# A change to a kernel

A Trainium2 kernel in raw Bass. Each change is traced through the code before it is run; then its result is given, and at the end why.

## The inputs

From the reference program:

~~~python
D_MODEL = 1024
BATCH = 1
SEQ = 512
DEPTH = 2
GRID_W = 64
D_GROUP = 256
N_GROUPS = 4
D_MIX = N_GROUPS * D_GROUP
HEAD_DIM = 64
CONV_A_WIDTH = 31
CONV_B_WIDTH = 3
SWA_Q_HEADS = D_GROUP // HEAD_DIM
SWA_KV_HEADS = 2
SWA_WINDOW = 128
SWA_BLOCK = 128
NA_HEADS = D_GROUP // HEAD_DIM
NA_KH_MAX = 8
NA_KW = 16
ROPE_THETA = 10000.0
EPS = 1e-6
NEG_INF = -1e30
SPLIT_SIZES = (
    D_GROUP, D_GROUP, D_GROUP,
    D_GROUP, D_GROUP, D_GROUP, D_GROUP,
    SWA_Q_HEADS * HEAD_DIM, SWA_KV_HEADS * HEAD_DIM,
    SWA_KV_HEADS * HEAD_DIM, D_GROUP,
    NA_HEADS * HEAD_DIM, NA_HEADS * HEAD_DIM,
    NA_HEADS * HEAD_DIM, D_GROUP,
)
D_IN = sum(SPLIT_SIZES)
POOL_GROUPS = 4
POOL_GROUP_DIM = D_MODEL // 16
POOL_WIDTH = POOL_GROUPS * POOL_GROUP_DIM
POOL_WINDOWS = (2, 4, 8, 16)
MLA_HEADS = 8
MLA_NOPE_DIM = D_MODEL // 16
MLA_ROPE_DIM = D_MODEL // 32
MLA_V_DIM = D_MODEL // 16
MLA_Q_RANK = 3 * D_MODEL // 8
MLA_KV_RANK = D_MODEL // 4
Q_BLOCK = 128
LRU_HEADS = 4
def setup_inputs(seed=0):
    out = dict(first_inputs(seed))
    for name, value in second_inputs(seed + 1).items():
        if name != "x":
            out[name + "_2"] = value
    return out
def setup_inputs(seed=0):
    import zlib
    import numpy as np
    out = dict(_drawn_inputs(seed))
    spreads = {}
    factors = {'conv_a_b': 4.096,
     'ln_a_g': 3.239,
     'ln_a_b': 8.0,
     'swa_sink': 8.0,
     'na_rpb': 8.0,
     'g_q_2': 8.0,
     'g_kv_2': 6.788,
     'b_lru_a_2': 48.336,
     'b_lru_x_2': 23.309,
     'b_gate_2': 8.0}
    for name, (base, spread) in spreads.items():
        noise = np.random.default_rng([zlib.crc32(name.encode()), seed]).standard_normal(out[name].shape)
        drawn = base * np.exp(spread * noise) if base else spread * noise
        out[name] = __import__('jax').numpy.asarray(drawn.astype(out[name].dtype))
    for name, factor in factors.items():
        out[name] = (out[name] * factor).astype(out[name].dtype)
    return out
~~~

## The kernel

This version passes the check below. Parts that the changes do not touch are left out, as marked.

~~~python
from contextlib import ExitStack
import numpy as np
import concourse.bass as bass
from concourse import mybir
F32 = mybir.dt.float32
F32R = mybir.dt.float32r
ALU = mybir.AluOpType
ACT = mybir.ActivationFunctionType
P = 128
S = 512
D = 1024
KT = D // P
DEPTH = 2
EPS = 1e-6
NEG = -8e30
HD = 64
GRID = 64
CONV_A = 31
PAD_A = CONV_A // 2
# ... lines 20 to 39 left out
GAINS = {"b1": (0, KT), "b2": (2 * KT, 3 * KT), "between": 4 * KT, "last": 5 * KT}
COUNTS = []
class Count:
    def __init__(self, sem, start, segments):
        self.sem, self.start, self.at_, off = sem, start, {}, 0
        for seg, reps, names in segments:
            for k, name in enumerate(names):
                assert (seg, name) not in self.at_, name
                self.at_[seg, name] = (off + k + 1, len(names))
            off += reps * len(names)
        self.total = off
        COUNTS.append(self)
    def at(self, l, name, seg="", i=0):
        k, step = self.at_[seg, name]
        return l * self.total + i * step + (self.start + k)
    def end(self):
        return self.start + DEPTH * self.total
class Own:
    def __init__(self, sem):
        self.sem, self.n, self.recent = sem, 0, []
    def step(self):
        self.n += 1
        self.recent.append((self.sem, self.n))
        return 1
# ... lines 64 to 66 left out
    def event(self, count, l, name, seg="", i=0):
        return self.reach(count.sem, count.at(l, name, seg, i))
    def last(self, behind=0):
        return self.recent[max(0, len(self.recent) - 1 - behind)]
# ... lines 71 to 75 left out
LN_STEP = 8
# ... lines 77 to 82 left out
IN_BANK = (26, CONV_A - 1)
# ... lines 84 to 114 left out
def _build(nc, dram, ctx):
    def sem(name):
        return ctx.enter_context(nc.semaphore(name))
    def sb(name, shape, dt=F32, where=ctx):
        return where.enter_context(nc.sbuf_tensor(name, shape, dt))
# ... lines 120 to 125 left out
    before = ExitStack()
    with before:
        W_raw = sb("W_raw", [P, SLOTS, 2048], F32, before)
    W = (W_hi, sb("W_lo", [P, SLOTS, 2048], F32R))
    PRE = sb("PRE", [P, 2, S])
    TMP = sb("TMP", [P, 2, S])
    ident = sb("ident", [P, P])
# ... lines 133 to 141 stand in the diff
    PARF = sb("PARF", [P, 6 * KT])
    banks = [ctx.enter_context(nc.psum_tensor(f"bank{i}", [P, S], F32)) for i in range(8)]
    G, SC, TB, OB, NB = banks[0:2], banks[2:4], banks[4:6], banks[6], banks[7]
# ... lines 145 to 159 left out
    act_step, dve_step, pool_step = sem("act_step"), sem("dve_step"), sem("pool_step")
    class Block:
        pass
    b1 = Block()
    b1.done = Count(sem("proj_done1"), 1, [("", 1, B1_CHUNKS)])
    split_names = b1_splits()
    b1.hi = Count(sem("split_hi1"), 0, [("", 1, split_names)])
    b1.lo = Count(sem("split_lo1"), 0, [("", 1, b1_splits(True))])
    b1.pre = Count(sem("pre1"), 0, [("", 1, [n for n in b1_splits(lag=1) if n[0] in "my"
                                              or n in ("cq0", "cq1", "ck0")])])
    freed = [c for c in B1_CHUNKS if c[:2] not in ("dq", "dk", "dv", "bc") and c != "ck1"]
    b1.free = Count(sem("proj_free1"), 1, [("", 1, freed)])
    b1.aux = Count(sem("act_aux1"), 0, [("", 1, ["av0", "av1", "dz0", "dz1", "bc0", "bc1", "cz0", "cz1", "bz0", "bz1",
                                                 "ln0", "ln1", "az0", "az1"])])
    steps = [str(i) for i in range(2 * STEPS)]
    b1.sc = Count(sem("scores1"), 0, [("", 1, steps)])
    b1.red = Count(sem("rowmax1"), 0, [("", 1, steps)])
    b1.ex = Count(sem("exp1"), 0, [("", 1, steps)])
    b1.pn = Count(sem("probs1"), 0, [("", 1, steps)])
    b1.tr = Count(sem("transposed1"), 0, [("", 1, steps)])
    b1.pv = Count(sem("attended1"), 1, [("", 1, steps)])
# ... lines 181 to 190 stand in the diff
    b2 = Block()
    lats = ["kv0", "kv1", "q00", "q01", "q2", "kr"]
# ... lines 193 to 201 left out
    b2.done = Count(sem("proj_done2"), 1, [("", 1, lats + pools[:2]), ("h0", 1, pair_chunks),
                                            ("h1", 1, last_pair(pair_chunks)), ("mid", 1, late + gates),
                                            ("m", 3, gates), ("out", 1, outs), ("f0", 1, ups),
                                            ("f", 3, downs + ups), ("f3", 1, downs)])
# ... lines 206 to 213 left out
    b2.hi = Count(sem("split_hi2"), 0, sp)
    b2.lo = Count(sem("split_lo2"), 0, sp)
    qnames = [f"q{jj}{a}" for jj in range(2) for a in range(2)]
    b2.pre = Count(sem("pre2"), 0, [("", 1, ["l3", "l4", "kr"]),
                                     ("h0", 1, qnames[:2] + ["uc0"] + qnames[2:] + ["uc1"]), ("h1", 1, qnames),
                                     ("mid", 1, mid),
                                     ("m", 3, ["b0", "b1"]), ("m3", 1, ["b0", "b1"]),
                                     ("f0", 1, ups), ("f", 3, ups), ("f3", 1, [f"x{n}" for n in range(KT)])])
    heads_free = [f"{n}{jj}{s}" for jj in range(2) for n, s in
                  (("q", 0), ("q", 1), ("g", 0), ("g", 1), ("g", 2), ("g", 3))]
    b2.free = Count(sem("proj_free2"), 1, [("", 1, ["kv0", "kv1", "kr"] + pools[:2]), ("h0", 1, heads_free),
                                            ("h1", 1, last_pair(heads_free)),
                                            ("mid", 1, late + gates), ("m", 3, gates), ("out", 1, outs),
                                            ("f", 3, downs), ("f3", 1, downs)])
    b2.aux = Count(sem("act_aux2"), 2, [("h0", 1, [c for c in pair_chunks if c[0] == "g"]),
                                         ("h1", 1, [c for c in pair_chunks if c[0] == "g" and c not in late]),
                                         ("mid", 1, ["ra0", "rx0", "lt0", "la0", "sq0",
                                                     "ra1", "rx1", "lt1", "la1", "sq1"] + late + ["rt0", "rt1"] + gates),
                                         ("m", 3, gates), ("f0", 1, ups), ("f", 3, ups)])
    ps = [f"{jj}{s}" for jj in range(2) for s in range(4)]
    b2.sc = Count(sem("scores2"), 0, [("h0", 1, ps), ("h1", 1, ps)])
    b2.red = Count(sem("rowmax2"), 1, [("h0", 1, ps), ("h1", 1, ps)])
    b2.ex = Count(sem("exp2"), 0, [("h0", 1, ps), ("h1", 1, ps)])
    b2.pn = Count(sem("probs2"), 0, [("h0", 1, ps), ("h1", 1, ps)])
    b2.tr = Count(sem("transposed2"), 0, [("h0", 1, ps), ("h1", 1, ps)])
    b2.pv = Count(sem("attended2"), 1, [("h0", 1, ps), ("h1", 1, ps)])
    b2.sm = Count(sem("small2"), 0, [("", 1, ["a0", "x0", "a1", "x1", "p0", "p1"])])
    b2.br = Count(sem("branches2"), 1, [("m", 3, ["0", "1"]), ("m3", 1, ["0", "1"])])
    b2.brf = Count(sem("merged2"), 2, [("m", 3, ["0", "1"]), ("m3", 1, ["0", "1"])])
    pairs2 = ["0", "1"]
    b2.vt = Count(sem("values_rows2"), 0, [("h0", 1, pairs2), ("h1", 1, pairs2)])
    b2.vd = Count(sem("values_done2"), 0, [("h0", 1, pairs2), ("h1", 1, pairs2)])
    b2.lru = Count(sem("lru_ready2"), 0, [("", 1, ["c0", "c1"])])
    norms2 = ["n", "kv", "q", "e"]
    b2.acc = Count(sem("norm_acc2"), 0, [("", 1, norms2)])
# ... lines 249 to 260 stand in the diff
        def t1(name, shape, dt=F32):
            return sb(name, shape, dt, m1)
        ACC1 = t1("ACC1", [P, S])
        PT1 = two("PT1", [P, 4, 256], m1)
        AQ, AK, AV = two("AQ", [P, 2, S], m1), two("AK", [P, 2, S], m1), two("AV", [P, 4, 256], m1)
# ... lines 266 to 270 left out
        HA = t1("HA", [P, 2, S + 2 * PAD_A])
        CA = t1("CA", [P, 2, S])
        CBX = t1("CBX", [P, 2 * S + P])
        CB = CBX[:, 0:2 * S].rearrange("p (a n) -> p a n", a=2)
        VT = CBX[:, :].rearrange("p (a n) -> p a n", a=2)
# ... lines 276 to 279 left out
    with m2:
# ... lines 281 to 284 left out
        HB = PAR2[:, P2["b_a"]:P2["b_a"] + 28]
        LS = t2("LS", [P, 16])
        IC = t2("IC", [P, 2, POOLPAD])
        RB2 = t2("RB2", [P, S])
# ... lines 289 to 295 stand in the diff
            PT2 = two("PT2", [P, 4, 256], m2a)
# ... lines 297 to 301 left out
        with m2b:
            L = t2("L", [P, 2, 5, S], F32, m2b)
            UP = t2("UP", [P, 2, S + POOLPAD], F32, m2b)
            SUMS = t2("SUMS", [P, 2, S + POOLPAD], F32, m2b)
    RB = L[:, 0, 0, :]
    RB1 = TMP[:, 1, :]
    block = ctx.enter_context(nc.Block())
    ACC2, ACCG = PR[:, 0, :], PR[:, 1, :]
# ... lines 310 to 320 left out
    def slot_of(b, l, k):
        return unit(b, l, k) % SLOTS
# ... lines 323 to 423 left out
    def by_tiles(pe, slot, src, ready, between={}, out=G):
        last = [None, None]
        for kt in range(KT):
            if kt in between:
                between[kt]()
            ready(kt)
            for c in range(2):
                for a, b in ((0, 0), (0, 1), (1, 0)):
                    last[c] = pe.matmul(out[c][:, :], w_tile(a, slot, kt, c * P, P), src[b][:, kt, :],
# ... lines 433 to 455 stand in the diff
                if reach[q][0] <= n < reach[q][1]:
                    mm = pe.transpose(TB[n // 2][:, (n % 2) * 256 + q * P:(n % 2) * 256 + (q + 1) * P],
                                      probs[:, q, n * P:(n + 1) * P], ident[:, :])
        return mm
    def pe_attend(pe, reach, values, probs):
# ... lines 461 to 463 left out
        for k, (n, qs) in enumerate(blocks):
            lo, hi = qs[0] * P, (qs[-1] + 1) * P
            for a, b in ((0, 0), (0, 1), (1, 0)):
                mm = pe.matmul(OB[:, lo:hi], values(a, n), probs[b][:, n, lo:hi], start=(k == 0 and a == 0 and b == 0),
# ... lines 468 to 507 left out
    def _(pe):
# ... lines 509 to 522 left out
        for l in range(DEPTH):
            RAW, NORMED = operands(l)
# ... lines 525 to 603 left out
            def attend(i):
# ... lines 605 to 611 left out
                if i < STEPS:
                    pair = i // 4
                    for k, (tile, r0, r1, slot, w) in enumerate(near_tiles(i)):
                        to = (slot - (1 if slot else 0)) // 2 * P if w == 1 else 0
                        for a, b in ((0, 0), (0, 1), (1, 0)):
                            mm = pe.matmul(OB[:, to:to + w * P], AV[a][r0:r1, tile, pair * P:(pair + 1) * P],
                                           near(PT1[b], i)[r0:r1, slot * P:(slot + w) * P],
                                           start=(k == 0 and a == 0 and b == 0), stop=(k == 2 and a == 1),
                                           skip_group_check=True)
                    mm.then_inc(b1.pv.sem, 1)
                    return
                pe_attend(pe, b1_reach(i), lambda p, n: AV[p][:, b1_keys(i)[n], 0:P], PT1).then_inc(b1.pv.sem, 1)
            def first_tiles(k, kind):
                def ready(kt):
                    early_tile(unit(1, l, k), kt)
# ... lines 627 to 642 stand in the diff
                mm.then_inc(b1.done.sem, 1)
# ... lines 644 to 651 left out
            for i in range(2 * STEPS):
# ... lines 653 to 663 left out
                for piece in PARTS.get(i, ()):
# ... lines 665 to 672 stand in the diff
                        mm = pe.matmul(NB[:, :], ones[:, :], CA[:, c, :], start=(c == 0), stop=(c == 1))
# ... lines 674 to 680 stand in the diff
            pe.wait_ge(b1.lo.sem, b1.lo.at(l, "yaz1"))
            three(pe, SC[0][:, :], third[:2], begun=True, more=True)
            for c in range(2):
                three(pe, G[c][:, :], chunk_pairs(slot_of(1, l, 14), c, RAW, range(2)), begun=True, more=True)
            pe.wait_ge(b1.lo.sem, b1.lo.at(l, f"y{2 * STEPS - 1}"))
            for c in range(2):
                three(pe, G[c][:, :], chunk_pairs(slot_of(1, l, 14), c, RAW, (LAST_Y,), LAST_Y), begun=True).then_inc(b1.done.sem, 1)
# ... lines 688 to 690 left out
        for l in range(DEPTH):
            if l:
                pe.wait_ge(b2.free.sem, b2.free.at(l, "kv0") - 1)
            else:
                pe.wait_ge(b1.free.sem, b1.free.at(DEPTH - 1, "o21"))
            def latent_tile(kt):
                if kt % 4 == 0:
# ... lines 698 to 706 stand in the diff
                if n < 2:
                    pe.wait_ge(b2.free.sem, b2.free.at(l, f"kv{n}"))
# ... lines 709 to 712 left out
                pairs = chunk_pairs(slot_of(2, l, k), c, H)
                if c == 0:
                    by_halves(G[0], 2, l, k, pairs).then_inc(b2.done.sem, 1)
# ... lines 716 to 730 stand in the diff
                    uk = 4 + 3 * jj
                    ju = unit(2, l, uk) + 6 * j
                    slot = slot_of(2, l, uk)
                    pe.wait_ge(w_lo, low_at(ju - EARLY))
                    def bank(count, name, back=0):
# ... lines 736 to 861 left out
            pe.wait_ge(b2.lo.sem, b2.lo.at(l, "b1", "m", 2))
# ... lines 863 to 865 left out
            pe.wait_ge(b2.lo.sem, b2.lo.at(l, "b1", "m3"))
            for c in range(2):
                three(pe, G[c][:, :], chunk_pairs(slot_of(2, l, 26), c, MRG)[6:], begun=True).then_inc(b2.done.sem, 1)
            for n in range(2, KT):
# ... lines 870 to 873 left out
                three(pe, G[c][:, :], chunk_pairs(slot_of(2, l, k), c, MRG)).then_inc(b2.done.sem, 1)
            def up(first, seg, i, bank_read):
                for n in range(KT):
# ... lines 877 to 887 left out
# ... lines 888 to 894 stand in the diff
# ... lines 895 to 905 left out
                    else:
# ... lines 907 to 920 stand in the diff
# ... lines 921 to 927 left out
        def prep(b, l, k):
# ... lines 929 to 931 left out
            parts = used(n)
            if parts[0].stop == P:
                ends = [t[:, n % SLOTS, :].rearrange("p (k n) -> p k n", n=256)[:, 0:len(parts), 0:P] for t in (W[0], W_raw)]
            else:
                ends = [t[:, n % SLOTS, 0:parts[-1].stop] for t in (W[0], W_raw)]
            nc.scalar.activation(ends[0], ends[1], ACT.Copy).then_inc(w_hi, own.reach(w_hi, n + 1))
# ... lines 938 to 956 stand in the diff
                if sink is not None:
                    act.wait_ge(*own.last(1))
                    nc.scalar.activation(SM[:, 8 + q:9 + q], PAR1[:, sink:sink + 1], ACT.Exp, bias=SM[:,
                                         2 + q:3 + q]) \
                        .then_inc(act_step, own.step())
# ... lines 962 to 966 left out
                else:
                    ins.then_inc(act_step, own.step())
        act.wait_ge(start, 1)
        nc.scalar.activation(EPSC[:, :], ones[:, 0:1], ACT.Copy, scale=EPS).then_inc(act_step, own.step())
# ... lines 971 to 999 left out
        for l in range(DEPTH):
            RAW, NORMED = operands(l)
# ... lines 1002 to 1050 left out
            def merged(name):
                c = int(name[2])
                act.wait_ge(b1.pre.sem, b1.pre.at(l, "y" + name))
# ... lines 1054 to 1060 stand in the diff
                hi(b1, l, f"m{k}", NORMED[0][:, k, :], PRE[:, k % 2, :])
# ... lines 1062 to 1087 left out
            for i in range(2 * STEPS):
# ... lines 1089 to 1119 left out
                if i < STEPS:
                    hi(b1, l, f"y{i}", by_columns(RAW[0][r, 6 + h // 2, :])[:, 32 * half:32 * half + 32],
                       PRE[r, i % 2, 0:256].rearrange("p (c r) -> p c r", r=8))
# ... lines 1123 to 1129 stand in the diff
            else:
# ... lines 1131 to 1134 left out
            for k in range(KT):
# ... lines 1136 to 1139 left out
                if l + 1 < DEPTH:
                    col = GAINS["b1"][l + 1] + k
                    hi(b1, l + 1, f"n{k}", NORMED[0][:, k, :], X[:, k, :], scale=PARF[:, col:col + 1])
                else:
                    hi(b2, 0, f"n{k}", H[0][:, k, :], X[:, k, :], scale=GX[:, k:k + 1])
                    if k == KT - 2:
                        prep(2, 0, 1)
# ... lines 1147 to 1160 stand in the diff
                hi(b2, l, f"l{k}", lat(0, k), PRE[:, k % 2, :])
# ... lines 1162 to 1168 stand in the diff
            hi(b2, l, "kr", K2[0][64:96, 1, :], PRE[64:96, 1, :])
            act.wait_ge(*own.last(1))
            nc.scalar.activation(spare_a[:, :], ones[:, 0:1], ACT.Copy).then_inc(act_step, own.step())
# ... lines 1172 to 1314 left out
            nc.scalar.activation(spare_a[:, :], ones[:, 0:1], ACT.Copy).then_inc(act_step, own.step())
# ... lines 1316 to 1318 left out
            for k in range(KT):
# ... lines 1320 to 1323 left out
                if l + 1 < DEPTH:
# ... lines 1325 to 1331 stand in the diff
        def lo(b, l, name, out, in_, hi_, seg="", i=0, half=False, behind=1):
# ... lines 1333 to 1338 left out
            ins.then_inc(b.lo.sem, own.event(b.lo, l, name, seg, i))
# ... lines 1340 to 1361 stand in the diff
            nc.vector.tensor_scalar(HB[:, 0:28], HB[:, 0:28], 0.5, None, ALU.mult) \
# ... lines 1363 to 1367 left out
        def recurrence(l, n):
# ... lines 1369 to 1394 left out
            else:
# ... lines 1396 to 1399 left out
                nc.vector.tensor_scalar(LS[:, 12:14], LS[:, 10:12], 4.0, None, ALU.mult).then_inc(dve_step, own.step())
# ... lines 1401 to 1427 stand in the diff
            nc.vector.scalar_tensor_tensor(to[1][:, k, :], X[:, k, :], gain, to[0][:, k, :].bitcast(F32),
                                           ALU.mult, ALU.subtract).then_inc(b.lo.sem, own.event(b.lo, l, f"n{k}"))
        def squares(acc, src, first, ready=None):
            dve.wait_ge(*own.last(0))
            nc.vector.tensor_tensor(acc if first else PRE[:, 1, :], src, src, ALU.mult).then_inc(dve_step, own.step())
            if not first:
                dve.wait_ge(*own.last(0))
                ins = nc.vector.tensor_tensor(acc, acc, PRE[:, 1, :], ALU.add)
                if ready:
                    ins.then_inc(ready[0].sem, own.event(ready[0], ready[1], "n"))
                else:
                    ins.then_inc(dve_step, own.step())
        def row_max(b, l, name, reach, masks, scale, exp_scale, seg="", i=0, sink=None, at=(PR, 0)):
# ... lines 1441 to 1475 left out
        between, mix = (PARF[:, g:g + KT] for g in (GAINS["between"], GAINS["b2"][0]))
# ... lines 1477 to 1484 left out
        for k in range(1, KT):
# ... lines 1486 to 1488 left out
            if k == KT - 1:
                ins.then_inc(b1.acc.sem, own.event(b1.acc, 0, "n"))
# ... lines 1491 to 1493 left out
        for l in range(DEPTH):
            dve.wait_ge(par_in, 16 * l + 16)
            dve.wait_ge(*own.last(1))
            nc.vector.tensor_scalar(PAR1[:, P1["conv_a_w"]:P1["conv_a_w"] + 2 * CONV_A], PAR1[:,
# ... lines 1498 to 1507 stand in the diff
            def conv_a(n):
                for _ in range(n):
                    j, c = next(taps)
                    src, w = HA[:, c, j:j + S], par("conv_a_w", c * CONV_A + j)
                    bank_, kept = (OB, NB)[c][:, :], CA[:, c, :]
                    acc, to = bank_ if j <= IN_BANK[c] else kept, bank_ if j < IN_BANK[c] else kept
# ... lines 1514 to 1519 left out
            def bias(h):
# ... lines 1521 to 1629 left out
            for k in range(KT + 1):
                if k < KT:
                    col = GAINS["b1"][l] + k
                    dve.wait_ge(*own.last(0))
                    nc.vector.scalar_tensor_tensor(PRE[:, k % 2, :], X[:, k, :], PARF[:, col:col + 1], NB[:, :],
                                                   ALU.mult, ALU.mult) \
# ... lines 1636 to 1641 stand in the diff
            gate_part("av1", CA[:, 1, :])
            gate_part("au1", HA[:, 1, PAD_A:PAD_A + S])
# ... lines 1644 to 1668 left out
            def norm_step(i, turn):
                if (i, turn) == (LN_STEP + 2, "exp"):
                    dve.wait_ge(b1.ss.sem, b1.ss.at(l, "mean"))
# ... lines 1672 to 1676 left out
                elif (i, turn) == (LN_STEP + 2, "probs"):
                    dve.wait_ge(*own.last(1))
                    nc.vector.tensor_tensor(ACC1[:, :], CA[:, 0, :], CA[:, 0, :], ALU.mult) \
                        .then_inc(dve_step, own.step())
                    square = HA[:, 0, PAD_A:PAD_A + S]
                    dve.wait_ge(*own.last(1))
# ... lines 1683 to 1692 stand in the diff
# ... lines 1693 to 1758 left out
            for k in range(KT):
# ... lines 1760 to 1768 left out
                else:
# ... lines 1770 to 1772 left out
                    if k == 0:
                        nc.vector.tensor_scalar(ACCG, square, gain2, None, ALU.mult).then_inc(dve_step, own.step())
# ... lines 1775 to 1777 left out
                    else:
                        nc.vector.scalar_tensor_tensor(ACCG, square, gain2, ACCG, ALU.mult, ALU.add) \
                            .then_inc(b2.acc.sem, own.event(b2.acc, 0, "n"))
# ... lines 1781 to 1783 left out
        def final_norm():
            for k in range(KT):
                col = GAINS["last"] + k
                dve.wait_ge(*own.last(1))
                nc.vector.scalar_tensor_tensor(X[:, k, :], X[:, k, :], PARF[:, col:col + 1], OB[:, :],
                                               ALU.mult, ALU.mult).then_inc(final.sem, own.event(final, 0, str(k)))
        def norm_between(ks):
            for k in ks:
                col = GAINS["between"] + k
                dve.wait_ge(*own.last(1))
# ... lines 1794 to 1818 stand in the diff
            for n in range(2):
                dve.wait_ge(b2.done.sem, b2.done.at(l, f"kv{n}"))
                dve.wait_ge(*own.last(1))
# ... lines 1822 to 1831 stand in the diff
                nc.vector.tensor_copy(GT[:, 2 + k, :], G[k % 2][:, :]).then_inc(dve_step, own.step())
                dve.wait_ge(*own.last(0))
                nc.vector.scalar_tensor_tensor(lat(1, k), GT[:, 2 + k, :], par("g_lat", k), lat(0, k).bitcast(F32),
                                               ALU.mult, ALU.subtract) \
                    .then_inc(b2.lo.sem, own.event(b2.lo, l, f"l{k}"))
# ... lines 1837 to 1846 stand in the diff
                                               NB[:, :], ALU.mult, ALU.mult) \
                    .then_inc(b2.pre.sem, own.event(b2.pre, l, f"l{k}"))
# ... lines 1849 to 1855 stand in the diff
# ... lines 1856 to 1869 left out
            def receive(name, out, seg):
                dve.wait_ge(b2.done.sem, b2.done.at(l, name, seg))
                dve.wait_ge(*own.last(1))
# ... lines 1873 to 1880 stand in the diff
# ... lines 1881 to 1884 left out
# ... lines 1885 to 1891 stand in the diff
# ... lines 1892 to 1954 left out
                        def at(part):
                            return Y[part][r, bass.ds(2 * j + (2 + jj), 1), half * 256:(half + 1) * 256].rearrange(
                                "p a n -> p (a n)")
# ... lines 1958 to 2039 left out
                nc.vector.tensor_scalar(PRE[:, c, :], SC[c][:, :], par("scale", c), None, ALU.mult) \
# ... lines 2041 to 2068 left out
                    def at(part):
                        return MRG[part][:, bass.ds(tile + c, 1), :].rearrange("p a n -> p (a n)")
# ... lines 2071 to 2076 left out
            for k in range(KT):
# ... lines 2078 to 2089 left out
                if k:
                    dve.wait_ge(*own.last(1))
# ... lines 2092 to 2098 stand in the diff
                for n in range(KT):
# ... lines 2100 to 2104 left out
            def down(seg, i, after=False):
                for n in range(KT):
# ... lines 2107 to 2117 left out
                    if l + 1 == DEPTH and n == KT - 1:
                        dve.wait_ge(*own.last(0))
                        nc.vector.tensor_tensor(PRE[:, 1, :], X[:, n, :], X[:, n, :], ALU.mult) \
                            .then_inc(b2.acc.sem, own.event(b2.acc, l + 1, "n"))
                    else:
                        squares(ACC2, X[:, n, :], n == 0, (b2.acc, l + 1) if n == KT - 1 else None)
                    if l + 1 < DEPTH:
# ... lines 2125 to 2141 stand in the diff
    t = np.arange(S, dtype=f)
# ... lines 2143 to 2155 left out
    parts = []
# ... lines 2157 to 2166 left out
def unit_of(w, col, width=256):
# ... lines 2168 to 2271 left out
~~~

## The check

Each version is built for the chip and then run in the instruction-level simulator with its race detector on. The run must end, and the outputs must be finite and agree with the reference within bounds. A version can fail by a data race, a semaphore race, a deadlock, NaN or inf, wrong values, a read of memory that it has not written, or a refusal by the build. The simulator fills memory that was never written with NaN and refuses most reads of bytes that still belong to an earlier tile. The race detector takes semaphore waits and drains, with what follows from them, as order. Queue order serves between TensorE's matmuls and transposes, except in the row-tile case below; on another engine it does not order a compute instruction's write after an earlier compute instruction's read, whatever the distance. It also counts as data races, when nothing orders them, two engines on one PSUM bank and 32-partition quadrant, reads included; two matmuls from different row tiles of one tiling mode into one bank and quadrant; and two Pool instructions in which different Q7 cores both read or both write the same 16 partitions, the cores being counted from each operand's start partition. A wait on an engine's compute instruction covers its earlier compute instructions. Most reads of SBUF or PSUM bytes last written under another tensor's name are refused, padding included.

## Change 1, to the kernel above

~~~diff
--- before.py
+++ after.py
@@ -133,9 +133,6 @@
     ones = sb("ones", [P, P])
     PR = sb("PR", [P, 2, S])
     SM = sb("SM", [P, 16])
-    NR = sb("NR", [P, 8])
-    MEAN = sb("MEAN", [P, 8])
-    EPA = sb("EPA", [P, 4])
     GX = sb("GX", [P, 2 * KT])
     SPARES = sb("SPARES", [P, 4])
     spare, spare_a, spare_v, EPSC = (SPARES[:, n:n + 1] for n in range(4))
@@ -181,10 +178,7 @@
     norms1 = ["n", "mean", "var"]
     b1.acc = Count(sem("norm_acc1"), 0, [("", 1, norms1)])
     b1.ss = Count(sem("norm_sum1"), 0, [("", 1, norms1)])
-    b1.ms = Count(sem("norm_mean1"), 0, [("", 1, ["n"])])
     b1.rt = Count(sem("norm_root1"), 0, [("", 1, ["n", "var"])])
-    b1.dg = Count(sem("norm_diag1"), 0, [("", 1, ["n", "var"])])
-    b1.bc = Count(sem("norm_spread1"), 0, [("", 1, ["n", "var"])])
     b1.vt = Count(sem("values_rows1"), 0, [("", 1, ["0", "1", "c"])])
     b1.vd = Count(sem("values_done1"), 0, [("", 1, ["0", "1", "c"])])
     b1.layer = Count(sem("layer1"), 1, [("", 1, ["end"])])
@@ -249,12 +243,10 @@
     b2.ss = Count(sem("norm_sum2"), 0, [("", 1, norms2)])
     b2.ms = Count(sem("norm_mean2"), 0, [("", 1, ["n", "kv", "q"])])
     b2.rt = Count(sem("norm_root2"), 0, [("", 1, ["n", "kv", "q"])])
-    b2.dg = Count(sem("norm_diag2"), 0, [("", 1, norms2)])
-    b2.bc = Count(sem("norm_spread2"), 0, [("", 1, norms2)])
     b2.layer = Count(sem("layer2"), 1, [("", 1, ["end"])])
     bf = Block()
-    bf.ss, bf.ms, bf.rt = (Count(sem(f"norm_{n}F"), 0, [("", 1, ["n"])]) for n in ("sum", "mean", "root"))
-    bf.dg, bf.bc = (Count(sem(f"norm_{n}F"), 0, [("", 1, ["between", "n"])]) for n in ("diag", "spread"))
+    bf.ss = Count(sem("norm_sumF"), 0, [("", 1, ["n"])])
+    bf.rt = Count(sem("norm_rootF"), 0, [("", 1, ["between", "n"])])
     final = Count(sem("final"), 0, [("", 1, [str(k) for k in range(KT)])])
     m1 = ExitStack()
     with m1:
@@ -289,7 +281,7 @@
         m2g = ExitStack()
         with m2g:
             GT = t2("GT", [P, 16, S], F32, m2g)
-        QS = GT[:, 15, :]
+        QS, EPA = GT[:, 15, :], GT[:, 7, :]
         MRG = two("MRG", [P, KT, S], m2)
         m2a = ExitStack()
         with m2a:
@@ -433,23 +425,15 @@
                                         start=(kt == 0 and a == 0 and b == 0),
                                         stop=(kt == KT - 1 and a == 1), skip_group_check=True)
         return last
-    def pe_sums(pe, b, l, name, accs, ready=None, last=None):
+    def pe_totals(pe, b, l, name, parts, bank=NB, ready=None):
         count, at = ready or (b.acc, l)
         pe.wait_ge(count.sem, count.at(at, name))
-        for n, acc in enumerate(accs):
-            for t in range(4):
-                mm = pe.matmul(NB[:, 4 * n + t:4 * n + t + 1], acc[:, t * P:(t + 1) * P], ones[:, 0:1],
-                               start=True, stop=n > 0 or last is None, skip_group_check=True)
-                if last is not None and n == 0:
-                    mm = pe.matmul(NB[:, t:t + 1], last[:, t * P:(t + 1) * P], ones[:, 0:1], start=False, stop=True,
-                                   skip_group_check=True)
+        for n, acc in enumerate(parts):
+            to = bank[n] if isinstance(bank, tuple) else bank
+            own_bank = isinstance(bank, tuple)
+            mm = pe.matmul(to[:, :], ones[:, :], acc, start=(own_bank or n == 0),
+                           stop=(own_bank or n == len(parts) - 1), skip_group_check=True)
         mm.then_inc(b.ss.sem, 1)
-    def pe_spread(pe, b, l, name, diagonal=TMP[:, 0, :], bank=NB):
-        pe.wait_ge(b.dg.sem, b.dg.at(l, name))
-        for t in range(4):
-            mm = pe.matmul(bank[:, t * P:(t + 1) * P], ones[:, :], diagonal[:, t * P:(t + 1) * P],
-                           start=True, stop=True, skip_group_check=True)
-        mm.then_inc(b.bc.sem, 1)
     def pe_transposes(pe, reach, probs=PR):
         for n in range(max(reach[0][1], reach[1][1])):
             for q in range(2):
@@ -627,16 +611,17 @@
                     if kind:
                         pe.wait_ge(b1.lo.sem, b1.lo.at(l, f"{kind}{kt}"))
                 return ready
-            norms = (lambda: pe_sums(pe, b1, l, "n", (ACC1,)), lambda: pe_spread(pe, b1, l, "n"))
+            def totals():
+                pe_totals(pe, b1, l, "n", (ACC1[:, :],))
             begin_unit(1, l, 0)
             free_bank(0)
-            for mm in by_tiles(pe, slot_of(1, l, 0), RAW, first_tiles(0, "n"), dict(zip((2, 6), norms)) if l else {}):
+            for mm in by_tiles(pe, slot_of(1, l, 0), RAW, first_tiles(0, "n"), {2: totals} if l else {}):
                 mm.then_inc(b1.done.sem, 1)
             if l:
                 chunk("av1")
                 chunk("au1")
             else:
-                for mm in by_tiles(pe, slot_of(1, l, 1), RAW, first_tiles(1, ""), dict(zip((4, 6), norms)), out=TB):
+                for mm in by_tiles(pe, slot_of(1, l, 1), RAW, first_tiles(1, ""), {4: totals}, out=TB):
                     mm.then_inc(b1.done.sem, 1)
             begin_unit(1, l, 2)
             for mm in by_tiles(pe, slot_of(1, l, 2), NORMED, first_tiles(2, "m"), out=SC):
@@ -665,8 +650,6 @@
                     part(*piece)
                 if i in FILL and i not in PARTS:
                     chunk(FILL[i])
-                if i == LN_STEP + 3:
-                    pe_spread(pe, b1, l, "var")
                 if i == LN_STEP + 1:
                     pe.wait_ge(b1.acc.sem, b1.acc.at(l, "mean"))
                     for c in range(2):
@@ -674,7 +657,7 @@
                     mm.then_inc(b1.ss.sem, 1)
                 attend(i)
                 if i == LN_STEP + 2:
-                    pe_sums(pe, b1, l, "var", (ACC1,), last=HA[:, 0, PAD_A:PAD_A + S])
+                    pe_totals(pe, b1, l, "var", (ACC1[:, :], HA[:, 0, PAD_A:PAD_A + S]))
             begin_unit(1, l, 15)
             third = chunk_pairs(slot_of(1, l, 15), 0, RAW)
             three(pe, SC[0][:, :], third[2:LAST_Y] + third[LAST_Y + 1:], more=True)
@@ -698,9 +681,8 @@
                     pe.wait_ge(w_lo, low_at(unit(2, l, 0) - EARLY, kt < 4))
                 pe.wait_ge(b2.lo.sem, b2.lo.at(l, f"n{kt}"))
             for mm in by_tiles(pe, slot_of(2, l, 0), H, latent_tile,
-                               {2: lambda: pe_sums(pe, b2, l, "n", (ACC2,)),
-                                6: lambda: pe_spread(pe, b2, l, "n", bank=OB)} if l else
-                               {6: lambda: pe_sums(pe, b2, l, "n", (ACC2, ACCG))}):
+                               {2: lambda: pe_totals(pe, b2, l, "n", (ACC2,), OB)} if l else
+                               {6: lambda: pe_totals(pe, b2, l, "n", (ACC2, ACCG), (NB, OB))}):
                 mm.then_inc(b2.done.sem, 1)
             for n, name in enumerate(lats[2:] + pools[:2]):
                 k, c = 1 + n // 2, n % 2
@@ -716,15 +698,9 @@
                 else:
                     three(pe, G[1][:, :], pairs).then_inc(b2.done.sem, 1)
                 if name == "q00":
-                    if not l:
-                        pe_spread(pe, b2, l, "n", bank=OB)
-                        pe_spread(pe, bf, 0, "between", TMP[:, 1, :], TB[0])
-                    pe_sums(pe, b2, l, "kv", (ACC2,))
-                if name == "q01":
-                    pe_spread(pe, b2, l, "kv")
+                    pe_totals(pe, b2, l, "kv", (ACC2,))
                 if name == "lr0":
-                    pe_sums(pe, b2, l, "q", (ACC2,))
-            pe_spread(pe, b2, l, "q")
+                    pe_totals(pe, b2, l, "q", (ACC2,))
             for j in range(2):
                 pe.wait_ge(b2.lo.sem, b2.lo.at(l, "l2"))
                 for jj in range(2):
@@ -888,7 +864,7 @@
                     else:
                         three(pe, G[n % 2][:, :], pairs).then_inc(b2.done.sem, 1)
                     if seg == "f0" and n == 0:
-                        pe_sums(pe, b2, l, "e", (ACC2,))
+                        pe_totals(pe, b2, l, "e", (ACC2,))
             def down(first, seg, i, last_up):
                 for n in range(KT):
                     if n % 2 == 0:
@@ -907,14 +883,12 @@
                         three(pe, G[n % 2][:, :], pairs).then_inc(b2.done.sem, 1)
             pe.wait_ge(b2.lo.sem, b2.lo.at(l, f"e{KT - 2}", "n2"))
             up(30, "f0", 0, lambda n: pe.wait_ge(b2.free.sem, b2.free.at(l, f"o{6 + n}", "out")))
-            pe_spread(pe, b2, l, "e", PR[:, 1, :])
             for f in range(3):
                 down(34 + 8 * f, "f", f, lambda count, n: count.at(l, "u0", "f", f) + (n - KT))
                 up(38 + 8 * f, "f", f,
                    lambda n: pe.wait_ge(b2.free.sem, b2.free.at(l, f"d{6 + n}", "f", f)))
             down(58, "f3", 0, lambda count, n: count.at(l, f"u{n}", "f", 2))
-        pe_sums(pe, bf, 0, "n", (ACC2,), (b2.acc, DEPTH), PRE[:, 1, :])
-        pe_spread(pe, bf, 0, "n", bank=OB)
+        pe_totals(pe, bf, 0, "n", (ACC2, PRE[:, 1, :]), OB, (b2.acc, DEPTH))
     @block.scalar
     def _(act):
         own = Own(act_step)
@@ -938,19 +912,20 @@
         def hi(b, l, name, out, in_, seg="", i=0, **more):
             act.wait_ge(*own.last(1))
             nc.scalar.activation(out, in_, ACT.Copy, **more).then_inc(b.hi.sem, own.event(b.hi, l, name, seg, i))
-        def root(b, l, name, w=4):
+        def root_table():
             act.wait_ge(*own.last(0))
             nc.scalar.activation(spare_a[:, :], ones[:, 0:1], ACT.Sqrt).then_inc(act_step, own.step())
+        def root_of_total(b, l, name, n, bank=NB, out=None):
+            root_table()
+            act.wait_ge(b.ss.sem, b.ss.at(l, name))
+            act.wait_ge(*own.last(1))
+            nc.scalar.activation(bank[:, :] if out is None else out, bank[:, :], ACT.Sqrt, bias=EPSC[:, :], scale=1.0 / n) \
+                .then_inc(b.rt.sem, own.event(b.rt, l, name))
+        def root_of_mean(b, l, name, out):
+            root_table()
             act.wait_ge(b.ms.sem, b.ms.at(l, name))
             act.wait_ge(*own.last(1))
-            nc.scalar.activation(NR[:, 0:w], MEAN[:, 0:w], ACT.Sqrt).then_inc(b.rt.sem, own.event(b.rt, l, name))
-        def root_of_sums(b, l, name, n):
-            act.wait_ge(*own.last(0))
-            nc.scalar.activation(spare_a[:, :], ones[:, 0:1], ACT.Sqrt).then_inc(act_step, own.step())
-            act.wait_ge(b.ss.sem, b.ss.at(l, name))
-            act.wait_ge(*own.last(1))
-            nc.scalar.activation(NR[:, 0:4], NB[:, 0:4], ACT.Sqrt, bias=EPSC[:, :], scale=1.0 / n) \
-                .then_inc(b.rt.sem, own.event(b.rt, l, name))
+            nc.scalar.activation(out, TMP[:, 0, :], ACT.Sqrt).then_inc(b.rt.sem, own.event(b.rt, l, name))
         def exps(b, l, name, reach, scale, sink=None, seg="", i=0, at=(PR, 0)):
             act.wait_ge(b.red.sem, b.red.at(l, name, seg, i))
             for q in range(2):
@@ -1054,7 +1029,7 @@
                 hi(b1, l, "y" + name, RAW[0][:, (2 if name[:2] == "bz" else 0) + c, :], PRE[:, filled(name) % 2, :])
             if l:
                 begin("av0")
-            root(b1, l, "n")
+            root_of_total(b1, l, "n", D)
             begin("av1")
             for k in range(KT):
                 act.wait_ge(b1.pre.sem, b1.pre.at(l, f"m{k}"))
@@ -1123,7 +1098,7 @@
                 else:
                     hi(b1, l, f"y{i}", RAW[0][r, 4 + h // 2, half * 256:(half + 1) * 256], PRE[r, i % 2, 0:256])
                 if i == LN_STEP + 2:
-                    root_of_sums(b1, l, "var", 2 * P)
+                    root_of_total(b1, l, "var", 2 * P)
             act.wait_ge(b1.layer.sem, b1.layer.at(l, "end"))
             if l + 1 < DEPTH:
                 load_b1(l + 1)
@@ -1147,14 +1122,20 @@
         for l in range(DEPTH):
             if l:
                 prep(2, l, 1)
-            root(b2, l, "n", 4 if l else 8)
+            if l:
+                root_of_total(b2, l, "n", D, OB, RB2[:, :])
+            else:
+                root_of_mean(b2, l, "n", RB2[:, :])
+                act.wait_ge(*own.last(1))
+                nc.scalar.activation(NB[:, :], NB[:, :], ACT.Sqrt, bias=EPSC[:, :], scale=1.0 / D) \
+                    .then_inc(bf.rt.sem, own.event(bf.rt, 0, "between"))
             prep(2, l, 2)
             def q_latent(k):
                 act.wait_ge(b2.done.sem, b2.done.at(l, ("q00", "q01", "q2")[k]))
                 col = P2["g_lat"] + k
                 hi(b2, l, f"l{k}", lat(0, k), G[k % 2][:, :], scale=PAR2[:, col:col + 1])
             q_latent(0)
-            root(b2, l, "kv")
+            root_of_mean(b2, l, "kv", NB[:, :])
             prep(2, l, 3)
             for k in (3, 4):
                 act.wait_ge(b2.pre.sem, b2.pre.at(l, f"l{k}"))
@@ -1162,7 +1143,7 @@
             q_latent(1)
             q_latent(2)
             prep(2, l, 4)
-            root(b2, l, "q")
+            root_of_mean(b2, l, "q", NB[:, :])
             act.wait_ge(b2.pre.sem, b2.pre.at(l, "kr"))
             act.wait_ge(*own.last(1))
             nc.scalar.activation(K2[0][64:96, 0, :], PRE[64:96, 1, :], ACT.Copy).then_inc(act_step, own.step())
@@ -1325,7 +1306,7 @@
                     act.wait_ge(b2.pre.sem, b2.pre.at(l, f"x{k}", "f3"))
                     col = GAINS["b2"][l + 1] + k
                     hi(b2, l + 1, f"n{k}", H[0][:, k, :], X[:, k, :], scale=PARF[:, col:col + 1])
-        root(bf, 0, "n")
+        root_of_total(bf, 0, "n", D, OB)
     @block.vector
     def _(dve):
         own = Own(dve_step)
@@ -1340,22 +1321,10 @@
         def mark(count, l, name, seg="", i=0):
             dve.wait_ge(*own.last(0))
             nc.vector.memset(spare_v[:, :], 0.0).then_inc(count.sem, own.event(count, l, name, seg, i))
-        def diagonals(b, l, name, spread=True):
+        def inverse(b, l, name, out, root):
             dve.wait_ge(b.rt.sem, b.rt.at(l, name))
             dve.wait_ge(*own.last(1))
-            nc.vector.reciprocal(NR[:, 0:4], NR[:, 0:4]).then_inc(dve_step, own.step())
-            diagonal(b, l, name, TMP[:, 0, :], 0)
-            if spread:
-                dve.wait_ge(b.bc.sem, b.bc.at(l, name))
-        def diagonal(b, l, name, out, col):
-            for t in range(4):
-                dve.wait_ge(*own.last(1 if t else 0))
-                ins = nc.vector.tensor_scalar(out[:, t * P:(t + 1) * P], ident[:, :], NR[:, col + t:col + t + 1],
-                                              None, ALU.mult)
-                if t == 3:
-                    ins.then_inc(b.dg.sem, own.event(b.dg, l, name))
-                else:
-                    ins.then_inc(dve_step, own.step())
+            nc.vector.reciprocal(out, root).then_inc(dve_step, own.step())
         def layer_params(l):
             dve.wait_ge(par_in, 32 * l + 96)
             dve.wait_ge(*own.last(1))
@@ -1401,27 +1370,17 @@
                 dve.wait_ge(*own.last(1))
                 nc.vector.tensor_scalar(LS[:, 14:16], LS[:, 10:12], -4.0, None, ALU.mult) \
                     .then_inc(ls_ready, own.reach(ls_ready, l + 1))
-        def mean(b, l, name, n=D, eps=None):
+        def mean(b, l, name, n):
             dve.wait_ge(b.ss.sem, b.ss.at(l, name))
             dve.wait_ge(*own.last(1))
-            if eps is None:
-                ins = nc.vector.tensor_scalar(MEAN[:, 0:4], NB[:, 0:4], 1.0 / n, EPS, ALU.mult, ALU.add)
-            else:
-                ins = nc.vector.scalar_tensor_tensor(MEAN[:, 0:4], NB[:, 0:4], 1.0 / n, eps, ALU.mult, ALU.add)
-            ins.then_inc(b.ms.sem, own.event(b.ms, l, name))
-        def spread_scale(b, l, name):
+            nc.vector.scalar_tensor_tensor(TMP[:, 0, :], NB[:, :], 1.0 / n, EPA, ALU.mult, ALU.add) \
+                .then_inc(b.ms.sem, own.event(b.ms, l, name))
+        def scale_of_total(b, l, name):
             dve.wait_ge(b.ss.sem, b.ss.at(l, name))
             dve.wait_ge(*own.last(1))
-            nc.vector.tensor_scalar(NR[:, 0:4], NB[:, 0:4], 1.0 / D, EPS, ALU.mult, ALU.add).then_inc(dve_step, own.step())
+            nc.vector.tensor_scalar(NB[:, :], NB[:, :], 1.0 / D, EPS, ALU.mult, ALU.add).then_inc(dve_step, own.step())
             dve.wait_ge(*own.last(0))
-            nc.vector.reciprocal(NR[:, 0:4], NR[:, 0:4]).then_inc(dve_step, own.step())
-            for t in range(4):
-                dve.wait_ge(*own.last(1 if t else 0))
-                ins = nc.vector.tensor_scalar(PR[:, 1, t * P:(t + 1) * P], ident[:, :], NR[:, t:t + 1], None, ALU.mult)
-                if t == 3:
-                    ins.then_inc(b.dg.sem, own.event(b.dg, l, name))
-                else:
-                    ins.then_inc(dve_step, own.step())
+            nc.vector.reciprocal(RB, NB[:, :]).then_inc(dve_step, own.step())
         def norm_lo(b, l, k, gain, to=H):
             dve.wait_ge(b.hi.sem, b.hi.at(l, f"n{k}"))
             dve.wait_ge(*own.last(1))
@@ -1498,10 +1457,7 @@
                                     P1["conv_a_w"]:P1["conv_a_w"] + 2 * CONV_A], 0.5, None, ALU.mult) \
                 .then_inc(dve_step, own.step())
             RAW, NORMED = operands(l)
-            mean(b1, l, "n")
-            diagonals(b1, l, "n")
-            dve.wait_ge(*own.last(1))
-            nc.vector.tensor_copy(RB1[:, :], NB[:, :]).then_inc(dve_step, own.step())
+            inverse(b1, l, "n", NB[:, :], NB[:, :])
             def par(name, k=0):
                 return PAR1[:, P1[name] + k:P1[name] + k + 1]
             taps = iter([(j, c) for c in range(2) for j in range(CONV_A)])
@@ -1636,6 +1592,9 @@
                         .then_inc(b1.pre.sem, own.event(b1.pre, l, f"m{k}"))
                 if k:
                     lo(b1, l, f"m{k - 1}", NORMED[1][:, k - 1, :], PRE[:, (k - 1) % 2, :], NORMED[0][:, k - 1, :])
+                if k == 5:
+                    dve.wait_ge(*own.last(1))
+                    nc.vector.tensor_copy(RB1[:, :], NB[:, :]).then_inc(dve_step, own.step())
                 if k == KT - 1:
                     gate_part("av0", CA[:, 0, :])
             gate_part("au0", HA[:, 0, PAD_A:PAD_A + S])
@@ -1683,10 +1642,9 @@
                     nc.vector.tensor_tensor(square, CA[:, 1, :], CA[:, 1, :], ALU.mult) \
                         .then_inc(b1.acc.sem, own.event(b1.acc, l, "var"))
                 elif (i, turn) == (LN_STEP + 3, "exp"):
-                    diagonals(b1, l, "var", spread=False)
+                    inverse(b1, l, "var", NB[:, :], NB[:, :])
                 elif i == LN_STEP + 4:
                     c = ("exp", "probs").index(turn)
-                    dve.wait_ge(b1.bc.sem, b1.bc.at(l, "var"))
                     dve.wait_ge(*own.last(1))
                     nc.vector.tensor_tensor(CA[:, c, :], CA[:, c, :], NB[:, :], ALU.mult) \
                         .then_inc(dve_step, own.step())
@@ -1794,25 +1752,16 @@
                 nc.vector.scalar_tensor_tensor(X[:, k, :], X[:, k, :], PARF[:, col:col + 1], TB[0][:, :],
                                                ALU.mult, ALU.mult).then_inc(dve_step, own.step())
         for l in range(DEPTH):
-            if l:
-                mean(b2, l, "n")
-            else:
-                dve.wait_ge(b2.ss.sem, b2.ss.at(l, "n"))
-                dve.wait_ge(*own.last(1))
-                nc.vector.tensor_scalar(MEAN[:, 4:8], NB[:, 0:4], 1.0 / D, EPS, ALU.mult, ALU.add) \
-                    .then_inc(dve_step, own.step())
+            dve.wait_ge(b2.ss.sem, b2.ss.at(l, "n"))
+            dve.wait_ge(*own.last(1))
+            nc.vector.tensor_scalar(EPA, (NB, OB)[l][:, :], EPS / D, EPS * EPS, ALU.mult, ALU.add) \
+                .then_inc(dve_step, own.step())
+            if not l:
                 dve.wait_ge(*own.last(0))
-                nc.vector.tensor_scalar(EPA[:, :], MEAN[:, 4:8], EPS, None, ALU.mult).then_inc(dve_step, own.step())
+                nc.vector.scalar_tensor_tensor(TMP[:, 0, :], OB[:, :], 1.0 / D, EPA, ALU.mult, ALU.add) \
+                    .then_inc(b2.ms.sem, own.event(b2.ms, l, "n"))
                 dve.wait_ge(*own.last(0))
-                nc.vector.scalar_tensor_tensor(MEAN[:, 0:4], NB[:, 4:8], 1.0 / D, EPA[:, :], ALU.mult, ALU.add) \
-                    .then_inc(b2.ms.sem, own.event(b2.ms, l, "n"))
-            dve.wait_ge(*own.last(0))
-            nc.vector.tensor_scalar(EPA[:, :], MEAN[:, 0:4], EPS, None, ALU.mult).then_inc(dve_step, own.step())
-            diagonals(b2, l, "n", spread=False)
-            if not l:
-                dve.wait_ge(*own.last(1))
-                nc.vector.reciprocal(NR[:, 4:8], NR[:, 4:8]).then_inc(dve_step, own.step())
-                diagonal(bf, 0, "between", TMP[:, 1, :], 4)
+                nc.vector.tensor_scalar(EPA, TMP[:, 0, :], EPS, None, ALU.mult).then_inc(dve_step, own.step())
             dve.wait_ge(par_in, 32 * l + 96)
             def par(name, k=0):
                 return PAR2[:, P2[name] + k:P2[name] + k + 1]
@@ -1822,10 +1771,10 @@
                 nc.vector.tensor_copy(GT[:, n, :], G[n][:, :]).then_inc(b2.free.sem, own.event(b2.free, l, f"kv{n}"))
             for n in range(2):
                 squares(ACC2, GT[:, n, :], n == 0)
+            inverse(b2, l, "n", RB2[:, :], RB2[:, :])
+            if not l:
+                inverse(bf, 0, "between", TB[0][:, :], NB[:, :])
             mark(b2.acc, l, "kv")
-            dve.wait_ge(b2.bc.sem, b2.bc.at(l, "n"))
-            dve.wait_ge(*own.last(1))
-            nc.vector.tensor_copy(RB2[:, :], OB[:, :]).then_inc(dve_step, own.step())
             def q_latent(k):
                 dve.wait_ge(b2.hi.sem, b2.hi.at(l, f"l{k}"))
                 dve.wait_ge(*own.last(1))
@@ -1837,10 +1786,9 @@
                 squares(ACC2, GT[:, 2 + k, :], k == 0)
                 if k == 2:
                     mark(b2.acc, l, "q")
-            mean(b2, l, "kv", 2 * P, EPA[:, :])
+            mean(b2, l, "kv", 2 * P)
             q_latent(0)
-            diagonals(b2, l, "kv", spread=False)
-            dve.wait_ge(b2.bc.sem, b2.bc.at(l, "kv"))
+            inverse(b2, l, "kv", NB[:, :], NB[:, :])
             for k in (3, 4):
                 dve.wait_ge(*own.last(1))
                 nc.vector.scalar_tensor_tensor(PRE[:, k % 2, :], GT[:, k - 3, :], par("g_lat", k),
@@ -1849,7 +1797,6 @@
                 lo(b2, l, f"l{k}", lat(1, k), PRE[:, k % 2, :], lat(0, k))
             q_latent(1)
             if not l:
-                dve.wait_ge(bf.bc.sem, bf.bc.at(0, "between"))
                 norm_between(range(4))
             q_latent(2)
             if not l:
@@ -1873,8 +1820,8 @@
                 nc.vector.tensor_tensor(out, G[int(name[-1]) % 2][:, :], RB2[:, :], ALU.mult) \
                     .then_inc(b2.free.sem, own.event(b2.free, l, name, seg))
             receive("lr0", GT[:, 12, :], "")
-            mean(b2, l, "q", 3 * P, EPA[:, :])
-            diagonals(b2, l, "q", spread=False)
+            mean(b2, l, "q", 3 * P)
+            inverse(b2, l, "q", NB[:, :], NB[:, :])
             dve.wait_ge(b2.hi.sem, b2.hi.at(l, "kr"))
             for a in range(2):
                 dve.wait_ge(*own.last(1))
@@ -1885,7 +1832,6 @@
                 else:
                     ins.then_inc(dve_step, own.step())
             receive("lr1", GT[:, 13, :], "")
-            dve.wait_ge(b2.bc.sem, b2.bc.at(l, "q"))
             dve.wait_ge(*own.last(1))
             nc.vector.tensor_tensor(QS, CS2[:, :], NB[:, :], ALU.mult).then_inc(dve_step, own.step())
             dve.wait_ge(*own.last(1))
@@ -2092,7 +2038,7 @@
                     nc.vector.tensor_tensor(ACC2, ACC2, PRE[:, 1, :], ALU.add).then_inc(dve_step, own.step())
             mark(b2.acc, l, "e")
             mark(b2.layer, l, "end")
-            spread_scale(b2, l, "e")
+            scale_of_total(b2, l, "e")
             dve.wait_ge(*own.last(1))
             nc.vector.memset(spare_v[:, :], 0.0).then_inc(dve_step, own.step())
             def up(seg, i):
@@ -2125,17 +2071,13 @@
                         col = GAINS["b2"][l + 1] + n
                         norm_lo(b2, l + 1, n, PARF[:, col:col + 1])
             up("f0", 0)
-            dve.wait_ge(b2.bc.sem, b2.bc.at(l, "e"))
-            dve.wait_ge(*own.last(1))
-            nc.vector.tensor_copy(RB, NB[:, :]).then_inc(dve_step, own.step())
             for f in range(3):
                 down("f", f)
                 if f == 0 and l + 1 < DEPTH:
                     layer_params(l + 1)
                 up("f", f)
             down("f3", 0, True)
-        mean(bf, 0, "n")
-        diagonals(bf, 0, "n")
+        inverse(bf, 0, "n", OB[:, :], OB[:, :])
         final_norm()
 def tables():
     f = np.float32
~~~

### Trace

1. Diff hunks, in order.
- SBUF names NR, MEAN and EPA go (20 fp32 per partition).
- Counts b1.ms, b1.dg, b1.bc, b2.dg, b2.bc, bf.ms, bf.dg, bf.bc go; bf.rt gains "between".
- EPA becomes `GT[:, 7, :]`.
- pe_sums and pe_spread become pe_totals, which multiplies a full `ones` [128,128] by [128,512] into NB or OB.
- PE call sites: b1 "n" and "var" into NB; b2 "n" into (NB, OB) at l=0 and OB at l=1; "kv", "q", "e" into NB; final into OB.
- ScalarE: root_of_total and root_of_mean take the root over whole banks, TMP or RB2.
- VectorE: inverse, mean and scale_of_total work on [P,512]; the RB1 copy moves to k == 5; RB is written in scale_of_total.

2. pe_totals arithmetic. With all-ones stationary data, every output partition m gets the sum over partitions of acc[p, n], which is the per-token total already spread. Output is 512 fp32, one bank. For "var", the parts are ACC1 and HA's square: n=0 has start=True, n=1 has start=False and stop=True, both on NB, so they add. For the tuple (NB, OB) each matmul opens its own bank. The former scheme held 4 columns and a diagonal product; the value is the same.

3. Block 1 "n". PE writes NB and increments b1.ss. ScalarE does `act.wait_ge(b.ss.sem, ...)`, then Sqrt NB in place with bias EPSC and scale 1/D, incrementing rt. VectorE's inverse waits rt before its reciprocal in NB. Is any other reader of NB released by ss? `mean(b1, l, "n")` is removed, so none is. The bank passes PE, ScalarE, VectorE in a chain.

4. RB1 move. PRE for m0 to m7 reads NB throughout the KT loop, and the copy to RB1 at k == 5 reads the same unchanged NB. The first printed user of the gates is `gate_part("av0", ...)` at k == 7, after the copy. Whether gate_part reads RB1 is in left-out lines, but the copy precedes the call.

5. Block 1 "var". At LN_STEP+2 PE waits acc "var", then writes NB; ScalarE takes the root after ss; at LN_STEP+3 VectorE's `inverse(b1, l, "var", NB[:, :], NB[:, :])` waits rt. At LN_STEP+4 the two multiplies read NB on the same VectorE, with `own.last(1)` between. The removed b1.bc wait had its PE writer removed too.

6. Block 2 "n", l=0. PE: ACC2 to NB, ACCG to OB, then ss. VectorE: EPA = NB*EPS/D + EPS^2, then TMP0 = OB/D + EPA with ms, then EPA = TMP0*EPS. This equals the old MEAN formulas. ScalarE runs `root_of_mean(b2, l, "n", RB2[:, :])`, which waits ms, so its later in-place Sqrt of NB follows VectorE's NB read, as a wait on ms covers the earlier VectorE instruction. OB is read only by VectorE here. VectorE's next NB access, inverse "between", waits bf.rt. TMP0 is read by both engines at once, but that is SBUF and two reads.

7. Block 2 "n", l=1. PE runs `{2: lambda: pe_totals(pe, b2, l, "n", (ACC2,), OB)}` and increments b2.ss. VectorE: `dve.wait_ge(b2.ss.sem, b2.ss.at(l, "n"))`, then `tensor_scalar(EPA, (NB, OB)[l][:, :], ...)`; index 1 picks OB, a VectorE read of bank 6, all four quadrants. ScalarE: `root_of_total(b2, l, "n", D, OB, RB2[:, :])` does root_table, then `act.wait_ge(b.ss.sem, b.ss.at(l, name))`, then `own.last(1)`, then Sqrt of `bank[:, :]`, a ScalarE read of the same bank 6.

Question: does anything order those two reads? ScalarE's waits are b2.ss, incremented by PE, and those on its own earlier work. VectorE's are b2.ss and one on its own earlier work. The ms edge that orders l=0 is posted in `if not l:` on VectorE and waited for in the `else` branch on ScalarE, so l=1 skips both. VectorE meets b2.rt only in `inverse(b2, l, "n", ...)`, after kv0 and kv1 have been copied and squared, so after the EPA read. `prep(2, l, 1)` is ScalarE's earlier work, before the ss wait; its waits are partly left out, but `prep(2, 0, 1)` also runs from block 1 and the printed part only converts weights.

The values survive in order, since ScalarE writes RB2 rather than OB. Even so, the Trainium skill's PSUM page says a ScalarE read with a VectorE read on one bank and quadrant raises PSUM_COLLISION, and the check counts reads. The same ss increment releases both reads, and nothing else separates them.

8. "kv" and "q". VectorE's mean reads NB after ss and writes TMP0 with ms; ScalarE's root_of_mean waits ms and writes NB; VectorE's inverse waits rt. NB passes PE, VectorE, ScalarE, VectorE, each hop waited. These formulas use EPA, written under GT earlier in each layer. The printed GT writes up to mean "q" name slots 0 to 4 and 12, so slot 7 is kept as far as the printed lines show.

9. "e" and final. scale_of_total reads and writes NB on VectorE alone after ss, then reciprocal to RB. For the final norm, ScalarE takes the root of OB after ss and VectorE's inverse waits rt. No second pair of engines meets on one bank. Each VectorE instruction has one PSUM tensor input, and PSUM writes are fp32.

10. Weighing. No build refusal, wait without its increment or formula error appeared in the printed lines. The fault of step 7 is met in block 2's second layer on every schedule: ScalarE and VectorE both read OB after the same b2.ss value with no edge between them. The forecast is a PSUM bank conflict reported as a data race; hidden ordering in left-out waits is the only remaining doubt.

Verdict before the run: it fails with a data race (chance of passing: 5 in 100).

### Result

The version failed with a data race.

~~~text
RaceCondition: Single-core race (core 0)
READ(bank7) without proper synchronization with prior op WRITE(bank7) which is DVE instruction #848, but this READ is only synchronized with DVE instructions through #847.
Prior Instruction I-16460 : DVE Reciprocal wait:S[split_lo2]>=9 out=[dt.float32@bank7_set:[[512, 128], [1, 512]]] in=[dt.float32@bank7_set:[[512, 128], [1, 512]]]  update:S[dve_step]++1
Current Instruction I-16462 : DVE TensorScalarPtr wait:S[dve_step]>=433 out=[dt.float32@PRE_set+512:[[1024, 128], [1, 512]]] in=[dt.float32@GT_set:[[8192, 128], [1, 512]], dt.float32@PAR2_set+5:[[55, 128], [1, 1]], dt.float32@bank7_set:[[512, 128], [1, 512]]] op0=AluOpType.mult reverse0=False op1=AluOpType.mult reverse1=False apply_transpose=False is_tensor_scalar_addr=False is_scalar_tensor_tensor=True is_tensor_tensor_scan=False negate_second_output=False  update:S[pre2]++1
~~~

## Trying a fix

In block 2, layer 0, the reciprocal of `inverse(b2, l, "kv", NB[:, :], NB[:, :])`, DVE #848, writes bank7 (NB). Its wait, split_lo2>=9, is `own.last(1)` reaching past `squares` to l0's low part. The next instruction, for k = 3, writes PRE+512 and reads bank7, but its `own.last(1)` is dve_step>=433, the squares step, #847. Before the change, the b2.bc wait ordered NB through TensorE; its removal exposed this. `final_norm` has the same slip on OB. A repair can wait on the reciprocal itself; at the end of `inverse` that serves every caller. Step 7's separate fault also remains: in layer 1 both engines read OB after one b2.ss value. Waiting for b2.rt before the EPA read orders them, since the root goes to RB2 and leaves OB intact.

~~~diff
--- before.py
+++ after.py
@@ -1326,4 +1326,5 @@
             dve.wait_ge(*own.last(1))
             nc.vector.reciprocal(out, root).then_inc(dve_step, own.step())
+            dve.wait_ge(*own.last(0))
         def layer_params(l):
             dve.wait_ge(par_in, 32 * l + 96)
@@ -1755,4 +1756,6 @@
             dve.wait_ge(b2.ss.sem, b2.ss.at(l, "n"))
             dve.wait_ge(*own.last(1))
+            if l:
+                dve.wait_ge(b2.rt.sem, b2.rt.at(l, "n"))
             nc.vector.tensor_scalar(EPA, (NB, OB)[l][:, :], EPS / D, EPS * EPS, ALU.mult, ALU.add) \
                 .then_inc(dve_step, own.step())
~~~

The wait after each reciprocal covers the reads in the k = 3 step and in `final_norm`; no increment is added, so no count moves. In layer 1 the b2.rt wait puts VectorE's OB read after ScalarE's, and ScalarE's root needs only b2.ss and its own earlier work, so a deadlock is unlikely. Remaining risks are hidden uses of `GT[:, 7, :]` and of RB, now written earlier inside L. A pass is more likely than not. Chance of passing: 77 in 100.

The patched version deadlocked.

~~~text
DeadlockException: Deadlock detected!
simulate(): machine quiescent with 52 timeline(s) still parked — deadlock:
  core 0 I-1366: parked on SemWait { wait: SyncWait { sync_type: semaphore, id: 103, ant_name: Some("w_hi"), wait_mode: sem_ge_imm, wait_value: Some(102), wait_reg: None }, receive_overhead_ns: 35 }
  core 0 I-1367: parked on DeviceAcquire { device: Engine { engine: Pool, component: WAIT_STAGE }, role: OTHER, parts: DeviceParts { mask: 65535, mode: 0 } }
  core 0 I-1368: parked on DeviceAcquire { device: Engine { engine: Pool, component: WAIT_STAGE }, role: OTHER, parts: DeviceParts { mask: 65535, mode: 0 } }
  core 0 I-1369: parked on DeviceAcquire { device: Engine { engine: Pool, component: WAIT_STAGE }, role: OTHER, parts: DeviceParts { mask: 65535, mode: 0 } }
[cut]
~~~

### A second try, on top of the first

The kv race did not show again, but the run stopped before it could confirm the whole first patch; a fault of change 1 that the race hid now shows. The printed parked waits, cut after four, name Pool I-1366 at w_hi>=102. `prep` raises w_hi on ScalarE, so ScalarE likely stands before that preparation. `b2.ms` still lists n, kv and q, three increments a layer. With `mean(b2, l, "n")` gone, layer 1 posts no n. After layer 0's three, kv posts the fourth, while `b2.ms.at(1, "kv")` is 5. `root_of_mean(b2, l, "kv", NB[:, :])` never passes, and `prep(2, l, 3)` stands behind it; this assumes that `reach` yields 1, likely in its left-out lines. Layer 1 owes one increment, and the EPA instruction, in the place of n, can give it.

~~~diff
--- before.py
+++ after.py
@@ -1758,6 +1758,9 @@
             if l:
                 dve.wait_ge(b2.rt.sem, b2.rt.at(l, "n"))
-            nc.vector.tensor_scalar(EPA, (NB, OB)[l][:, :], EPS / D, EPS * EPS, ALU.mult, ALU.add) \
-                .then_inc(dve_step, own.step())
+            ins = nc.vector.tensor_scalar(EPA, (NB, OB)[l][:, :], EPS / D, EPS * EPS, ALU.mult, ALU.add)
+            if l:
+                ins.then_inc(b2.ms.sem, own.event(b2.ms, l, "n"))
+            else:
+                ins.then_inc(dve_step, own.step())
             if not l:
                 dve.wait_ge(*own.last(0))
~~~

Layer 1 then posts 4, 5 and 6 on b2.ms, as `at` expects, so both `root_of_mean` waits pass. The fourth increment follows the b2.rt wait, and so every ScalarE wait on b2.ms of layer 0; no semaphore race arises. The other changed counts, b1.ss, b1.rt, b2.ss, b2.rt, bf.ss and bf.rt, match their printed posts. Layer 1 and the final norm have not yet run to the end, so a further hidden fault in GT or RB is the risk. Chance of passing: 77 in 100.

The patched version passed the check.

The pass bears out the missing b2.ms increment. The second try's guesses, that `reach` yields 1 and where ScalarE stood, fit it. The patch cures both shown faults, but orders more than needed: `inverse` waits for callers with no reader next, and in layer 1 VectorE's kv copies now stand behind ScalarE's root. No run tested the OB ordering or the `final_norm` wait alone, and the patched version was not run on a chip.

## Why change 1 failed

The first rule is the checker's and the Trainium skill's: its VectorE page says that a same-engine read after write is not made safe by the drain. So under the check the reader needs an explicit drain or a wait that covers the writing instruction, on it, on a later one of that engine, or on another engine's instruction that had waited for it, and `own.last(1)` straight after the writer goes one too far back. Before the change the b2.bc wait protected the kv read. The stale reads measured there were a per-partition scalar and a tile's tail, so harm to this same-order PSUM read is not settled.

The second rule is that of a shared count: `at` adds a layer's whole total of names, so a layer that leaves out a post leaves the count one short for every later wait on it. Before the change `mean(b2, l, "n")` posted n in layer 1; `root_of_total` took its place there and needs no b2.ms, yet n stayed in the list.

The trace in hindsight. The forecast was right. It was reached by another cause than the one reported: step 7 decided it with ScalarE and VectorE reading OB in the second layer, while the message reports VectorE against itself on NB in the first.

Step 8 stops one hop short: it does not follow NB from the kv reciprocal to its next reader on VectorE itself. It also takes the wait on ms as met in both layers, without counting that layer 1 no longer posts n.

Step 10 is false in saying that no wait without its increment appeared in the printed lines: the b2.ms waits for kv in layer 1 lack one. It is false too in ranking a layer 1 fault as "a PSUM bank conflict reported as a data race", since the report is a read after write on one engine, and in its "the only remaining doubt".

Step 9 leaves out the like gap in `final_norm`.

No run reported step 7's pair, and it rests partly on left-out waits in `prep`. The patched version lacks it: for l=1 the OB read for EPA waits on b2.rt.

To carry over. When a change lets the same engine write a buffer that another engine wrote before, and drops the cross-engine wait, count for the first reader whether `own.last(1)` reaches the new writer or the instruction before it. When it drops a post in one layer only, recount every later wait on that semaphore, from that same layer on.
